# Two-sequence transformer trunk with attention, feed-forward and convolution layers

A Trainium2 kernel in Tile, and a series of changes to it. Each change is traced through the code, then its result is given.

The kernel carries 768 tokens (sequences of 512 and 256) through a trunk of attention, feed-forward and convolution layers. Most matmul operands are split into a high and a low float32r part, and `product` adds three PE matmuls per block in PSUM. In `mixer_attention` every piece of work is declared as an `Op` with an engine, a modelled cost and predecessors; `plan.order()` list-schedules these operations and `tc.manual_schedule` emits them in that order. A `Box` stands for one tile of a tag: `ring` hands the users of the tile `bufs` turns earlier to the new tile, and `first` makes the new tile's opening operation wait for them. Tile adds the semaphores and gives each tile its slot at its first write, so the order of the plan has to agree with the lifetimes that Tile sees.

## The inputs

The reference program's inputs, by name, type and shape:

~~~text
x_prompt: float32 [1, 512, 1024]
x_sample: float32 [1, 256, 1024]
p_prompt: float32 [2, 1, 512, 256]
p_sample: float32 [2, 1, 256, 256]
rel_bias: float32 [32, 16]
attn_w_qkv: float32 [1, 1024, 1536]
attn_w_o: float32 [1, 1024, 1024]
attn_sink: float32 [1, 16]
conv_w_in: float32 [1, 1024, 3072]
conv_w: float32 [1, 3, 1024]
conv_w_out: float32 [1, 1024, 1024]
mlp_w_up: float32 [2, 1024, 4096]
mlp_w_down: float32 [2, 4096, 1024]
ple_w_gate: float32 [2, 1024, 1024]
ple_w_proj: float32 [2, 256, 1024]
norm_mix: float32 [2, 1024]
norm_mlp: float32 [2, 1024]
norm_ple: float32 [2, 1024]
final_norm: float32 [1024]
~~~

## The kernel

This version passes the check below. Parts that the changes do not touch are left out, as marked.

~~~python
from contextlib import ExitStack
import numpy as np
import concourse.bass as bass
import concourse.tile as tile
from concourse import mybir
from concourse._compat import with_exitstack
from concourse.masks import make_identity
F32 = mybir.dt.float32
F32R = mybir.dt.float32r
AF = mybir.ActivationFunctionType
ALU = mybir.AluOpType
PSUM = bass.MemoryType.PSUM
DRAM = bass.MemoryType.DRAM
P = 128
D = 1024
KB = D // P
SEQS = (512, 256)
T = sum(SEQS)
HEADS, KV, HD = 16, 4, 64
REP = HEADS // KV
FF = 4096
EPS = 1e-6
NEG = -1e30
CH = 1024
BM, BS, BO, BT, BL = 1, 3, 1, 2, 5
NA = 2
import os
PRINT = None
FG = 4
NG = FF // (FG * P)
H = T // 2
SKEW = 511
ROWS = 32
EXP_LN = "natural_log_exp_and_others"
BACC = dict(dynamic_dma_scratch_size=512)
@with_exitstack
def trunk_kernel(ctx: ExitStack, tc: tile.TileContext, a: dict, out: bass.AP):
    nc = tc.nc
    act, dve, pe = nc.scalar, nc.vector, nc.tensor
    const = ctx.enter_context(tc.tile_pool(name="const", bufs=1))
    main = ctx.enter_context(tc.tile_pool(name="main", bufs=1))
    slots = ctx.enter_context(tc.tile_pool(name="slots", bufs=1))
    wp = ctx.enter_context(tc.tile_pool(name="wp", bufs=2))
    stat = ctx.enter_context(tc.tile_pool(name="stat", bufs=1))
    dram = ctx.enter_context(tc.tile_pool(name="dram", bufs=1, space=DRAM))
    tmp, turn, shift = None, 0, 0
    vec = const.tile([P, 7 * KB + 3 * KB], F32, name="vec")
    def gain(i, m):
        return vec[:, i * KB + m : i * KB + m + 1]
    def tap(t, m):
        return vec[:, (7 + t) * KB + m : (7 + t) * KB + m + 1]
    sink = const.tile([P, HEADS], F32, name="sink")
    nsink = const.tile([P, HEADS], F32, name="nsink")
    ident = const.tile([P, P], F32, name="ident")
    make_identity(nc, ident[:])
    ones32 = const.tile([P, P], F32, name="ones32")
    dve.memset(ones32[:], 1.0)
    ones = const.tile([P, P], F32R, name="ones")
    dve.tensor_copy(ones[:], ones32[:])
    eps = const.tile([P, 1], F32, name="eps")
    dve.memset(eps[:], EPS)
    def split(hi, lo, src):
        first = act.activation(hi, src, AF.Copy)
        dve.tensor_tensor(lo, src, hi.bitcast(F32), ALU.subtract)
        return first.ins
    def fetch(src):
        raw = wp.tile([P, CH], F32, name="wraw", bufs=3)
        nc.sync.dma_start(raw[:, : src.shape[1]], src)
        return raw
    def weight(src, n, raw=None, tag="w"):
# ... lines 71 to 74 left out
        hi, lo = (pool.tile([P, CH], F32R, tag=f"{tag}{p}", name=f"{tag}{p}", bufs=bufs) for p in ("hi", "lo"))
        split(hi[:, :m], lo[:, :m], raw[:, :m])
        return blocks(hi[:, :m], n), blocks(lo[:, :m], n)
    BANKS = {"A": 4, "C": 2, "B": 2}
    def bank(tag, name):
        return psum.tile([P, 512], F32, tag=tag, name=name, bufs=BANKS[tag])
# ... lines 81 to 86 left out
    def both(name="mm", tag=None):
        return [t[:, :H] for t in fresh(name, 2, tag)]
    def pieces(ps):
        return [(t, H * i, H * i + H) for i, t in enumerate(ps)]
    def group2(ps, terms, first=True, last=True):
        n = len(terms)
        for i, (wh, wl, xh, xl) in enumerate(terms):
# ... lines 94 to 110 left out
    def slot(i, name, dt=F32R, n=T):
        return (slots if i < 32 else more).tile([P, n], dt, tag=f"S{i}", name=name)
    def big(name, dt=F32):
        nonlocal turn
        if more is None:
            return tmp.tile([P, T], dt, tag="t", name=name)
        turn += 1
        return tmp.tile([P, T], dt, tag=f"q{turn % 6}", name=name, bufs=1)
# ... lines 119 to 122 left out
    def blocks(t, n):
        m = t.shape[1] // n
        return [t[:, i * m : (i + 1) * m] for i in range(n)]
    class Norm:
        n = T
        def __init__(self, i, name, places, acc, rstd=None):
            self.i, self.name, self.places, self.rplace = i, name, places, rstd
            self.xs = [], []
            self.acc = slot(acc, f"acc_{name}", F32)[:, : self.n]
# ... lines 132 to 146 left out
        def temp(self, name, dt=F32):
            if more is not None:
                return big(name, dt)[:, : self.n]
            return tmp.tile([P, T], dt, tag="n", name=name, bufs=3)[:, : self.n]
# ... lines 151 to 161 left out
        def sum_squares(self, psum, also=None, parts=None, tag=None):
# ... lines 163 to 169 left out
            if more is None:
                t = psum.tile([P, 1024], F32, tag="mm", name="ss")
# ... lines 172 to 182 left out
        def rstd_steps(self, psum, ss=None):
# ... lines 184 to 193 left out
            def root():
                act.activation(y, ln, AF.Exp, scale=-0.5)
            def square():
                act.activation(ln, y, AF.Square)
            def newton():
                dve.scalar_tensor_tensor(v, ln, -0.5, v, ALU.mult, ALU.mult)
            def result():
                if self.rplace is None:
                    self.r = stat.tile([P, n], F32, tag="rstd", name=f"rstd_{self.name}")[:]
# ... lines 203 to 208 left out
        def __init__(self, i, name, places, aside, acc, rstd=None):
            super().__init__(i, name, places, acc, rstd)
            self.free, self.x12 = list(places), list(aside)
            self.xs = {k: {} for k in (*QS7.values(), "x12")}
        def place(self):
            return slot(self.free.pop(0), "xs7")
# ... lines 215 to 242 left out
        def __init__(self, q1, q2, places, xs, m):
            self.q1, self.q2, self.places, self.xs, self.m = q1, q2, places, xs, m
        def keep(self, t, names):
            for j, k in enumerate(names):
                self.xs[k][self.m] = tuple(p[:, j * H : j * H + H] for p in t)
# ... lines 248 to 255 left out
        def high(self, i):
            t = [slot(self.places[2 * i + p], "t7") for p in range(2)]
            act.activation(t[0][:], (self.q1, self.q2)[i][:], AF.Copy)
            self.keep(t, (("t1", "t3"), ("t4", "t2"))[i])
            self.t = self.t + [t] if i else [t]
        def low(self, i):
            hi, lo = self.t[i]
            dve.tensor_tensor(lo[:], (self.q1, self.q2)[i][:], hi[:].bitcast(F32), ALU.subtract)
# ... lines 264 to 291 left out
    class Weights7:
        def __init__(self, src1, src2, plain=False):
            self.plain = plain
            self.raw = [fetch(src1), fetch(src2)]
            self.w, self.parts, self.due = {}, {}, set()
            if not plain:
                self.s = [more.tile([P, CH], F32, tag=f"sum{i}", name="sum", bufs=1) for i in range(2)]
# ... lines 299 to 306 left out
        def high(self, group):
            self.due.add(group)
            names = self.GROUPS[group]
            if group in ("s32", "s14"):
                src = self.s[group == "s14"][:]
            else:
                src = self.raw[group != "direct"][:, CH - 512 * len(names) :]
            n = len(names) * 512
            if group == "s32" or (self.plain and group == "direct"):
                tag = "z"
            else:
                tag = "v" if group == "w22" else None
            if tag is None:
                hi, lo = (wp.tile([P, CH], F32R, name=f"w{p}", bufs=2) for p in ("hi", "lo"))
            else:
                hi, lo = (more.tile([P, n], F32R, tag=f"{tag}{p}", name=f"{tag}{p}", bufs=1) for p in ("hi", "lo"))
            act.activation(hi[:], src, AF.Copy)
            self.parts[group] = hi, lo, src
            for i, k in enumerate(names):
                c = slice(512 * i, 512 * i + 512)
                self.w[k] = hi[:, c], lo[:, c]
        def low(self, group):
# ... lines 329 to 332 left out
            dve.tensor_tensor(lo[:], src, hi[:].bitcast(F32), ALU.subtract)
        def split(self, group):
            self.high(group)
            self.low(group)
        GROUPS = {
# ... lines 338 to 343 left out
    def product7(ps, w, key, xs, start, step=P, col=0):
# ... lines 345 to 348 left out
        for i, (a, b) in enumerate(terms):
            pe.matmul(ps, lhsT=a, rhs=b, start=start and i == 0, stop=i == len(terms) - 1, skip_group_check=True)
    pj = [dram.tile([KB, P, T], F32, name=f"pj{l}") for l in range(2)]
    class Op:
        def __init__(self, engine, cost, run, after, behind, tail):
            self.engine, self.cost, self.run, self.tail = engine, cost, run, tail
            self.after, self.behind = after, behind
            self.start = self.reach = None
    class Plan:
        OWN = {"PE": 0.0, "ACT": 0.13, "DVE": 0.12, "POOL": 0.1, "SP": 0.0}
        OTHER = {"PE": 0.22, "ACT": 0.15, "DVE": 0.14, "POOL": 0.3, "SP": 0.1}
        def __init__(self):
            self.ops, self.users, self.turns, self.last, self.opened, self.closed = [], {}, {}, {}, {}, set()
        def op(self, engine, cost, run, after=(), uses=(), behind=(), lands=None):
            flat = []
            for d in after:
                flat.extend(d if isinstance(d, (list, tuple)) else [d])
            o = Op(engine, cost, run, [d for d in flat if d is not None], list(behind), lands)
            for key in uses:
                assert key not in self.closed, key
                self.users.setdefault(key, []).append(o)
                if key in self.opened and self.opened[key] not in o.after:
                    o.behind.append(self.opened[key])
            self.ops.append(o)
            return o
        def take(self, key):
            self.opened.pop(key, None)
            self.closed.add(key)
            return self.users.pop(key, [])
        def ring(self, tag, bufs):
            n = self.turns.get(tag, 0)
            self.turns[tag] = n + 1
            return (tag, n), self.take((tag, n - bufs))
        def done(self, d, engine):
            if d.tail is not None:
                return d.landed
            return d.start + d.cost + (self.OWN if d.engine == engine else self.OTHER)[d.engine]
        def order(self):
            after = {id(o): 0 for o in self.ops}
            nexts = {id(o): [] for o in self.ops}
            for o in self.ops:
                for d in o.after + o.behind:
                    nexts[id(d)].append(o)
                after[id(o)] = len(o.after) + len(o.behind)
            for o in reversed(self.ops):
                tail = o.tail if o.tail is not None else self.OTHER[o.engine]
                o.reach = o.cost + max((n.reach + (tail if o in n.after else 0.0) for n in nexts[id(o)]), default=0.0)
            free = {e: 0.0 for e in self.OWN}
            waiting = {e: [] for e in self.OWN}
            pipe = 0.0
            def offer(o):
                o.ready = max(
                    [self.done(d, o.engine) for d in o.after] + [d.start for d in o.behind], default=0.0
                )
                waiting[o.engine].append(o)
            for o in self.ops:
                if after[id(o)] == 0:
                    offer(o)
            out = []
            while any(waiting.values()):
                best = None
                for e, os in waiting.items():
                    if os:
                        t = max(free[e], min(o.ready for o in os))
                        o = max((o for o in os if o.ready <= t), key=lambda o: o.reach)
                        if best is None or t < best[0]:
                            best = t, o
                t, o = best
                waiting[o.engine].remove(o)
                o.start = t
                free[o.engine] = t + o.cost
                if o.tail is not None:
                    pipe = max(pipe, t + o.cost + 1.7) + o.tail
                    o.landed = pipe + 0.3
                out.append(o)
                for n in nexts[id(o)]:
                    after[id(n)] -= 1
                    if after[id(n)] == 0:
                        offer(n)
            assert len(out) == len(self.ops)
            return out
    class Box:
        pass
    def mixer_attention():
        nonlocal tmp
        s1 = ExitStack()
        psum = s1.enter_context(tc.tile_pool(name="psA", bufs=1, space=PSUM))
        ap = s1.enter_context(tc.tile_pool(name="attn", bufs=2))
        tmp = s1.enter_context(tc.tile_pool(name="tmpA", bufs=3))
        KHI, KLO, QS = (0, 1, 4, 8), (2, 3, 5, 9), (6, 7, 14, 15, 10, 11, 12, 13)
        PB = {"mm0": 1, "mm1": 1, "S": BS, "O": BO, "PT": BT}
        W0 = SEQS[0]
        LW = 3 * P + 1
        plan = Plan()
        op = plan.op
        def A(n):
            return 0.095 + 0.00084 * n
        def V(n):
            return 0.067 + 0.00104 * n
        MM = {512: 0.2275, 256: 0.12}
        def new(tag, bufs, make):
# ... lines 450 to 453 left out
            return box
        def first(box, engine, cost, run, after=(), uses=(), lands=None):
            def start():
                box.t = box.make()
                run()
            behind = [box.ahead.op] if box.ahead is not None else []
            box.op = op(engine, cost, start, [box.free, *after], [box.key, *uses], behind, lands)
            plan.opened[box.key] = box.op
            return box.op
        def bank(tag, name="mm"):
            return new(tag, PB[tag], lambda: psum.tile([P, 512], F32, tag=tag, name=name, bufs=PB[tag]))
        def temp(tag, name, dt=F32):
            return new(tag, 3, lambda: tmp.tile([P, T], dt, tag=tag, name=name, bufs=3))
        def place(i, name, dt=F32R):
            return new(f"S{i}", 1, lambda: slot(i, name, dt))
        def dma(box, src, n, after=(), uses=(), queue="SP"):
            def run():
                d, s = src()
                (nc.sync if queue == "SP" else act).dma_start(d, s)
            lands = n / 400e3
            if box is not None and box.op is None:
                return first(box, queue, 0.46, run, after, uses, lands)
            return op(queue, 0.46, run, after, uses, lands=lands)
        def fetched(src):
            n = src.shape[1]
            raw = new("wraw", 3, lambda: wp.tile([P, CH], F32, name="wraw", bufs=3))
            raw.n = n
            raw.landed = [dma(raw, lambda: (raw.t[:, :n], src), P * 4 * n, uses=())]
            return raw
        def pair_tiles():
            box = new("w", 2, None)
            box.make = lambda: [wp.tile([P, CH], F32R, name=n, bufs=2) for n in ("whi", "wlo")]
            return box
        def prepared(raw, n):
            w, m = pair_tiles(), raw.n
            def high():
                act.activation(w.t[0][:, :m], raw.t[:, :m], AF.Copy)
                w.parts = blocks(w.t[0][:, :m], n), blocks(w.t[1][:, :m], n)
            def low():
                dve.tensor_tensor(w.t[1][:, :m], raw.t[:, :m], w.t[0][:, :m].bitcast(F32), ALU.subtract)
            hi = first(w, "ACT", A(m), high, [raw.landed], [raw.key])
            lo = op("DVE", V(m), low, [hi], [w.key, raw.key])
            w.ready = [hi, lo]
            w.keys = [w.key]
            return w
        def product(ps, w, xs, o, n, col=0, ks=None, start=True, stop=True, prev=None):
            ks = range(len(xs)) if ks is None else ks
            for i, k in enumerate(ks):
                def run(i=i, k=k):
                    c = slice(col, col + P)
                    wh, wl = w.parts[0][k][:, c], w.parts[1][k][:, c]
                    xh, xl = (p[:, o : o + n] for p in xs[k].parts())
                    for j, (a_, b_) in enumerate(((wh, xh), (wh, xl), (wl, xh))):
                        pe.matmul(
                            ps.t[:, :n],
                            lhsT=a_,
                            rhs=b_,
                            start=start and i == 0 and j == 0,
                            stop=stop and i == len(ks) - 1 and j == 2,
                        )
                args = "PE", 3 * MM[n], run, [w.ready, xs[k].ready, prev], [ps.key, *w.keys, *xs[k].keys]
# ... lines 515 to 519 left out
        def halves(w, xs, tags, col=0):
            o, out = 0, []
            for tag, n in zip(tags, SEQS):
                ps = bank(tag)
                out.append((ps, o, n, product(ps, w, xs, o, n, col)))
                o += n
            return out
        def split_op(hi, lo, src, n, ready, keys):
            def high():
                act.activation(hi.t[:, :n], src()[:, :n], AF.Copy)
            def low():
                dve.tensor_tensor(lo.t[:, :n], src()[:, :n], hi.t[:, :n].bitcast(F32), ALU.subtract)
            h = first(hi, "ACT", A(n), high, ready, keys)
            return h, first(lo, "DVE", V(n), low, [h], [*keys, hi.key])
        def block_of(hi, lo, ops):
            b = Box()
            b.keys, b.ready = [hi.key, lo.key], list(ops)
            b.parts = lambda: (hi.t, lo.t)
            return b
        x = []
        def pair(j, name, dt=F32):
            return new(f"x{j}", 1, lambda: main.tile([P, 2, T], dt, tag=f"x{j}", name=name))
# ... lines 542 to 547 left out
        ET = mybir.EngineType
        wide = first(ones512, "DVE", 0.45, widen)
        rb = new("rb", 1, lambda: ap.tile([32, HEADS], F32, name="rb", bufs=1))
        oh = new("bias", 4, lambda: ap.tile([32, 512], F32, tag="bias", name="oh", bufs=4))
        mk = new("bias", 4, lambda: ap.tile([HEADS, 512], F32, tag="bias", name="mk", bufs=4))
        p0 = [temp("t", "p") for _ in range(2)]
        w0 = new("wraw", 3, lambda: wp.tile([P, CH], F32, name="wraw", bufs=3))
# ... lines 555 to 566 left out
        w1 = fetched(a["proj"][0, 1])
        vec_in = dma(None, lambda: (vec[:], a["vec"][:]), 40960)
        x_in = []
        for m in range(KB):
            if m % 2 == 0:
                x.append(pair(m // 2, "x_in"))
            b = x[m // 2]
            x_in.append(dma(b, lambda b=b, m=m: (b.t[:, m % 2, :], a["x"][m]), 393216, uses=[] if m % 2 == 0 else [b.key]))
        wk = fetched(a["w_k"][0])
        sink_in = dma(None, lambda: (sink[:], a["sink"][:].broadcast_to([P, HEADS])), 8192)
        for u, v in zip(DMAS := [got[0][0], w0.landed[0], got[1][0], w0.landed[1], w1.landed[0], vec_in, *x_in, wk.landed[0], sink_in], DMAS[1:]):
            v.behind.append(u)
        def dummy(n):
            def run():
                for _ in range(n):
                    pe.matmul(warm.t[:], lhsT=ones[:], rhs=ones512.t[:, :512], start=True, stop=True)
            return run
        d0 = first(warm, "PE", 3 * 0.45, dummy(3), [wide], [ones512.key])
        bp = bank("PT", "bp")
        bps = first(
            bp, "PE", 1.0,
            lambda: pe.matmul(bp.t[:HEADS, :], lhsT=rb.t[:], rhs=oh.t[:], start=True, stop=True),
            [rb_in, oh_in, d0], [rb.key, oh.key],
        )
        brow = temp("t", "brow")
        rowed = first(
            brow, "DVE", V(512),
            lambda: dve.scalar_tensor_tensor(brow.t[:HEADS, :512], bp.t[:HEADS, :], -1.0, mk.t[:], ALU.mult, ALU.subtract),
            [bps, mk_in], [bp.key, mk.key],
        )
        turned = op("DVE", 0.1, lambda: dve.tensor_scalar(nsink[:], sink[:], -1.0, None, ALU.mult), [sink_in])
        d1 = op("PE", 3 * 0.3, dummy(3), [bps], [warm.key, ones512.key])
        wt = pair_tiles()
        wt.keys, wt.ready = [wt.key], []
        part0 = []
        for k in range(2):
            c = slice(512 * k, 512 * k + 512)
            hi, lo = place(10 + k, "p0h"), place(12 + k, "p0l")
            def wh(c=c, k=k):
                act.activation(wt.t[0][:, c], w0.t[:, c], AF.Copy)
                wt.parts = [blocks(t[:], 2) for t in wt.t]
            def wl(c=c):
                dve.tensor_tensor(wt.t[1][:, c], w0.t[:, c], wt.t[0][:, c].bitcast(F32), ALU.subtract)
            if k == 0:
                h = first(wt, "ACT", A(512), wh, [w0.landed[0]], [w0.key])
                ph = first(hi, "DVE", 0.5, lambda hi=hi: dve.tensor_copy(hi.t[:], p0[0].t[:]), [got[0]], [p0[0].key])
            else:
                h = op("ACT", A(512), wh, [w0.landed[1]], [wt.key, w0.key])
                ph = first(hi, "ACT", A(T), lambda hi=hi: act.activation(hi.t[:], p0[1].t[:], AF.Copy), [got[1]], [p0[1].key])
            pl = first(
                lo, "DVE", V(T),
                lambda hi=hi, lo=lo, k=k: dve.tensor_tensor(lo.t[:], p0[k].t[:], hi.t[:].bitcast(F32), ALU.subtract),
                [ph], [hi.key, p0[k].key],
            )
            l = op("DVE", V(512), wl, [h], [wt.key, w0.key])
            part0.append(block_of(hi, lo, [ph, pl, h, l]))
        w1 = prepared(w1, 2)
        def stored(t, l, m, ops):
            dma(None, lambda: (pj[l][m], t.t[:]), 393216, ops, [t.key])
        def projected(l, m, w, part, t, tags, vector):
            ops = []
            for ps, o, n, last in halves(w, part, tags, m % 4 * P):
                def run(ps=ps, o=o, n=n):
                    dst, src = t.t[:, o : o + n], ps.t[:, :n]
                    if vector:
                        dve.tensor_copy(dst, src)
                    else:
                        act.activation(dst, src, AF.Copy)
                e, c = ("DVE", V(n)) if vector else ("ACT", A(n))
                ops.append((first if o == 0 else lambda _, *z: op(*z))(t, e, c, run, [last], [ps.key] + ([t.key] if o else [])))
            stored(t, l, m, ops)
        HT = (("mm0", "mm1"), ("PT", "PT"), ("S", "S"))
        xs, acc, sqs = [], place(0, "acc", F32), []
        for m in range(KB):
            t = new("L", BL, lambda: ap.tile([P, 2 * LW], F32, tag="L", name="L", bufs=BL)[:, :T])
            projected(0, m, (wt, w1)[m // 4], part0, t, HT[m % 3], m in (2, 5))
            b, hi, lo = x[m // 2], place(16 + m, "xs_mix0"), place(24 + m, "xs_mix0")
            def xin(m=m, b=b):
                return b.t[:, m % 2, :]
            def high(m=m, hi=hi, xin=xin):
                act.activation(hi.t[:], xin(), AF.Copy, scale=gain(0, m))
            def low(m=m, hi=hi, lo=lo, xin=xin):
                dve.scalar_tensor_tensor(lo.t[:], xin(), gain(0, m), hi.t[:].bitcast(F32), ALU.mult, ALU.subtract)
            h = first(hi, "ACT", A(T) + 0.09, high, [x_in[m], vec_in], [b.key])
            l = first(lo, "DVE", V(T) + 0.06, low, [h], [b.key, hi.key])
            xs.append(block_of(hi, lo, [h, l]))
            if m == 0:
                added = first(acc, "ACT", A(T), lambda xin=xin: act.activation(acc.t[:], xin(), AF.Square), [x_in[m]], [b.key])
            else:
                sq = temp("n", "sq")
                s = first(sq, "ACT", A(T), lambda xin=xin, sq=sq: act.activation(sq.t[:], xin(), AF.Square), [x_in[m]], [b.key])
                added = op(
                    "DVE", V(T), lambda sq=sq: dve.tensor_tensor(acc.t[:], acc.t[:], sq.t[:], ALU.add),
                    [added, s], [acc.key, sq.key],
                )
        wk = prepared(wk, KB)
        skew = dram.tile([HEADS, (ROWS + 1) * SKEW], F32, name="skew")
        skewed = dma(
            None,
            lambda: (
                skew[:, : ROWS * SKEW].rearrange("h (i m) -> h i m", i=ROWS),
                brow.t[:HEADS, None, :SKEW].broadcast_to([HEADS, ROWS, SKEW]),
            ),
            1046528 * 3, [rowed], [brow.key],
        )
        kps = halves(wk, xs, ("PT", "PT"))
        ah, al = temp("n", "ah", F32R), temp("n", "al", F32R)
        split = split_op(ah, al, lambda: acc.t, T, [added], [acc.key])
        sso = []
        for o, n in ((0, W0), (W0, SEQS[1])):
            ps = bank("S", "ss")
            def run(ps=ps, o=o, n=n):
                for i, z in enumerate((ah, al)):
                    pe.matmul(ps.t[:, :n], lhsT=ones[:], rhs=z.t[:, o : o + n], start=i == 0, stop=i == 1)
            sso.append((ps, o, n, first(ps, "PE", 2 * MM[n], run, [split], [ah.key, al.key])))
        v, ln, y = (temp("n", name) for name in ("v", "ln", "y"))
        vs, lns = [], []
        for i, (ps, o, n, last) in enumerate(sso):
            f = first if i == 0 else lambda _, *z: op(*z)
            vs.append(f(v, "DVE", V(n), lambda ps=ps, o=o, n=n: dve.tensor_scalar(
                v.t[:, o : o + n], ps.t[:, :n], 1.0 / D, EPS, ALU.mult, ALU.add), [last], [ps.key] + ([v.key] if i else [])))
            lns.append(f(ln, "ACT", A(n), lambda ps=ps, o=o, n=n: act.activation(
                ln.t[:, o : o + n], ps.t[:, :n], AF.Ln, scale=1.0 / D, bias=eps[:]), [last], [ps.key] + ([ln.key] if i else [])))
        root = first(y, "ACT", A(T), lambda: act.activation(y.t[:], ln.t[:], AF.Exp, scale=-0.5), [lns], [ln.key])
        sq2 = op("ACT", A(T), lambda: act.activation(ln.t[:], y.t[:], AF.Square), [root], [ln.key, y.key])
        newton = op("DVE", V(T), lambda: dve.scalar_tensor_tensor(
            v.t[:], ln.t[:], -0.5, v.t[:], ALU.mult, ALU.mult), [vs, sq2], [v.key, ln.key])
        r = new("rstd", 1, lambda: stat.tile([P, T], F32, tag="rstd", name="rstd_mix0"))
        rstd = first(r, "DVE", V(T), lambda: dve.scalar_tensor_tensor(
            r.t[:], v.t[:], 1.5, y.t[:], ALU.add, ALU.mult), [newton], [v.key, y.key])
        rc = new("rc", 1, lambda: ap.tile([P, T // P], F32, name="rc", bufs=1))
        rt = bank("O", "rt")
        def columns():
            for n in range(T // P):
                pe.transpose(rt.t[:, n : n + 1], r.t[0:1, n * P : (n + 1) * P], ident[0:1, 0:1])
        tr = first(rt, "PE", 0.4, columns, [rstd, d1], [r.key])
        rcs = first(rc, "DVE", 0.1, lambda: dve.tensor_copy(rc.t[:], rt.t[:, : T // P]), [tr], [rt.key])
        def scaled(ps, t, neg, tag):
            ops = []
            for i, (b, o, n, last) in enumerate(ps):
                def run(b=b, o=o, n=n):
                    if neg:
                        dve.scalar_tensor_tensor(
                            t.t[:, o : o + n], b.t[:, :n], -(HD**-0.5), r.t[:, o : o + n], ALU.mult, ALU.mult
                        )
                    else:
                        dve.tensor_tensor(t.t[:, o : o + n], b.t[:, :n], r.t[:, o : o + n], ALU.mult)
# ... lines 714 to 719 left out
        def keys(c, ps, tag):
            parts = scaled(ps, temp(tag, "kt"), False, tag)
            for j in range(2):
                g = 2 * c + j
                for kept, places, (part, ready) in ((khh, KHI, parts[0]), (kll, KLO, parts[1])):
                    dst = kept[g] = place(places[g], "kk")
                    dst.ready = []
                    for i in range(2):
                        def ends(dst=dst, part=part, i=i, j=j):
                            return (
                                dst.t[64 * i : 64 * i + 64, :].bitcast(F32),
                                part.t[64 * j : 64 * j + 64, :].bitcast(F32),
                            )
                        dst.ready.append(dma(dst, ends, 196608, [ready], [part.key] + ([dst.key] if i else [])))
        def queries(c, w, tags, tag):
            parts = scaled(halves(w, xs, tags), temp(tag, "qt"), True, tag)
            for j in range(2):
                h = 2 * c + j
                dst = qst[h] = place(QS[h % 8], "q")
                dst.ready = []
                for i, (part, ready) in enumerate(parts):
                    def ends(dst=dst, part=part, i=i, j=j):
                        return (
                            dst.t[64 * i : 64 * i + 64, :].bitcast(F32),
                            part.t[64 * j : 64 * j + 64, :].bitcast(F32),
                        )
                    dst.ready.append(dma(dst, ends, 196608, [ready], [part.key] + ([dst.key] if i else [])))
        wq = [prepared(fetched(a["w_q"][0]), KB)]
        keys(0, kps, "t")
        wv = []
        wq.append(prepared(fetched(a["w_q"][1]), KB))
        raws = [fetched(a["w_v"][:, o : min(o + T, 2 * CH)]) for o in (0, T, 2 * T)]
        queries(0, wq[0], ("mm0", "mm1"), "n")
        for i, raw in enumerate(raws):
            hi, lo = place((4, 8, 10)[i], "wvh"), place((5, 9, 11)[i], "wvl")
            h, l = split_op(hi, lo, lambda raw=raw: raw.t, raw.n, [raw.landed], [raw.key])
            for j in range(raw.n // 256):
                b = Box()
                b.parts = lambda hi=hi, lo=lo, j=j: [t.t[:, 256 * j : 256 * j + 256] for t in (hi, lo)]
                b.ready, b.keys = [h, l], [hi.key, lo.key]
                wv.append(b)
        queries(1, wq[1], ("S", "S"), "t")
        vv = ap.tile([P, T // P, KV, 2, HD], F32R, name="vv", bufs=1)
        vready = {}
# ... lines 764 to 766 left out
                def run(k=k):
                    xh, xl = (t[:, n * P : (n + 1) * P] for t in xs[k].parts())
                    wh, wl = wv[k].parts()
                    pe.matmul(ps.t[:, :256], lhsT=xh, rhs=wh, start=k == 0, stop=False)
                    pe.matmul(ps.t[:, :256], lhsT=xh, rhs=wl, start=False, stop=False)
                    pe.matmul(ps.t[:, :256], lhsT=xl, rhs=wh, start=False, stop=k == KB - 1)
# ... lines 773 to 778 left out
            def src():
                return ps.t[:, :256].rearrange("p (g d) -> p g d", g=KV)
            def high():
                act.activation(hi, src(), AF.Copy, scale=rc.t[:, n : n + 1])
            def low():
                dve.scalar_tensor_tensor(lo, src(), rc.t[:, n : n + 1], hi.bitcast(F32), ALU.mult, ALU.subtract)
# ... lines 785 to 789 left out
        def load_bias(g):
            biases[g] = []
            for hp in range(2):
                b = new("bias", 4, lambda: ap.tile([P, 2, 384], F32, name="bias", bufs=4))
# ... lines 794 to 804 left out
        def attend(g, n, lo_blk, hi_blk):
# ... lines 806 to 810 left out
            mn = new("mn", 2, lambda: ap.tile([P, REP], F32, name="mn"))
            sm = new("sm", 2, lambda: ap.tile([P, REP], F32, name="sm"))
            lg, sums = [], []
            for h in range(REP):
                hp, j = divmod(h, 2)
                H_ = REP * g + h
                if j == 0:
                    L = new("L", BL, lambda: ap.tile([P, 2 * LW], F32, tag="L", name="L", bufs=BL).rearrange(
# ... lines 819 to 822 left out
                L = lg[hp]
                S = bank("S", "S")
# ... lines 825 to 839 left out
                def exponent(L=L, j=j, h=h):
                    act.activation(L.t[:, j, : 1 + w], L.t[:, j, : 1 + w], AF.Exp, bias=mn.t[:, h : h + 1], scale=-1.0,
                                   accum_out=sm.t[:, h : h + 1])
# ... lines 843 to 856 left out
            O = bank("O", "O")
            last = None
            for b in range(nk):
# ... lines 860 to 868 left out
                ph = new("ph", 2, lambda: ap.tile([P, 512], F32R, name="ph", bufs=2))
                pl = new("pl", 2, lambda: ap.tile([P, 512], F32R, name="pl", bufs=2))
# ... lines 871 to 873 left out
                def pv(b=b, part=None, i=0):
                    vb = vv[:, k0 + b, g, :, :].rearrange("p a d -> p (a d)")
                    pe.matmul(O.t[:], lhsT=vb, rhs=part.t[:], start=b == 0 and i == 0, stop=b == nk - 1 and i == 1)
                for i, (part, ready) in enumerate(((ph, hi), (pl, lo))):
                    run = lambda b=b, part=part, i=i, pv=pv: pv(b, part, i)
                    if last is None:
                        last = first(O, "PE", 0.2275, run, [ready, vready[k0 + b]], [part.key])
                    else:
                        last = op("PE", 0.2275, run, [ready, last, vready[k0 + b]], [O.key, part.key])
            ot = new("ot", 1, lambda: ap.tile([64, 512], F32, name="ot", bufs=1))
            o_ = first(ot, "ACT", A(512), lambda: act.activation(ot.t[:], O.t[64:128, :], AF.Copy), [last], [O.key])
            for j in range(2):
                def joined(j=j):
                    dst = heads[g].t[64 * j : 64 * j + 64, :, n * P : (n + 1) * P]
                    top = O.t[0:64, :].rearrange("p (c j q) -> p c j q", c=2, j=2)[:, :, j, :]
                    bot = ot.t[:].rearrange("p (c j q) -> p c j q", c=2, j=2)[:, :, j, :]
                    dve.tensor_tensor(dst, top, bot, ALU.add)
                args = "DVE", V(256), joined, [o_, last]
                if n == 0 and j == 0:
                    hparts[g] = [first(heads[g], *args, [O.key, ot.key])]
                else:
                    hparts[g].append(op(*args, [O.key, ot.key, heads[g].key]))
        khh_, kll_ = khh, kll
        def group_of_heads(g):
            heads[g] = pair(g, "heads")
            lo_blk = 0
            for s in SEQS:
                hi_blk = lo_blk + s // P
                for n in range(lo_blk, hi_blk):
                    attend(g, n, lo_blk, hi_blk)
                lo_blk = hi_blk
        def split_heads(g):
            for i in range(2):
                hi, lo = place(16 + 2 * g + i, "aos"), place(24 + 2 * g + i, "aos")
                ops = split_op(hi, lo, lambda i=i: heads[g].t[:, i, :], T, hparts[g], [heads[g].key])
                aos[2 * g + i] = block_of(hi, lo, ops)
        def load_part(ms):
            for m in ms:
                xa[m] = place(m, "xa", F32)
                xa[m].ready = [dma(xa[m], lambda m=m: (xa[m].t[:], a["x"][m]), 393216)]
        def output_part(m, w, n, col=0):
            ops = []
            for ps, o, e, last in halves(w, [aos[k] for k in range(n)], ("mm0", "mm1"), col):
                def run(ps=ps, o=o, e=e):
                    dve.tensor_tensor(xa[m].t[:, o : o + e], xa[m].t[:, o : o + e], ps.t[:, :e], ALU.add)
                op("DVE", V(e), run, [last, xa[m].ready], [ps.key, xa[m].key])
        def unit(c, tag):
            queries(c, prepared(fetched(a["w_q"][c]), KB), ("mm0", "mm1"), tag)
        def second_keys():
            keys(1, halves(prepared(fetched(a["w_k"][1]), KB), xs, ("mm0", "mm1")), "t")
# ... lines 924 to 928 left out
                def high(k=k, raw=raw):
                    act.activation(ps[0].t[:, k, :], raw.t[:, :T], AF.Copy)
                def low(k=k, raw=raw):
                    dve.tensor_tensor(ps[1].t[:, k, :], raw.t[:, :T], ps[0].t[:, k, :].bitcast(F32), ALU.subtract)
# ... lines 933 to 971 left out
            output_part(m, prepared(fetched(a["w_o1"][m - 4]), 6), 6)
        split_heads(3)
        with s1:
            with tc.manual_schedule(engines={ET.Activation, ET.PE, ET.DVE, ET.SP, ET.Pool}):
                for o in plan.order():
                    o.run()
            if PRINT:
                PRINT(plan)
        return [xa[m].t for m in range(KB)], tuple([aos[k].parts()[p][:] for k in range(KB)] for p in range(2))
    xa, aos = mixer_attention()
    psum = ctx.enter_context(tc.tile_pool(name="ps", bufs=8, space=PSUM))
    more = ctx.enter_context(tc.tile_pool(name="more", bufs=1))
    tmp = ctx.enter_context(tc.tile_pool(name="tmpB", bufs=1))
    pairs = [main.tile([P, 2, T], F32, tag=f"x{j}", name="x") for j in range(KB // 2)]
    def x(m, o=0, n=T):
        return pairs[m // 2][:, m % 2, o : o + n]
    def add(m, ps, src=None):
        src = x(m) if src is None else src
        for t, o, e in pieces(ps):
            dve.tensor_tensor(x(m)[:, o:e], src[:, o:e], t, ALU.add)
    PAIRED = [m + i for m in range(KB // 2) for i in (0, KB // 2)]
    def project_add(w, first, src, norm, behind):
        for i, m in enumerate(PAIRED):
            ps = both()
            group2(ps, terms_of(weight(w[m], KB) if i else first, src))
            add(m, ps)
            norm.block(m, x(m))
            behind(i)
    def up_chunk(l, u):
        f = 4 * (u // 2) + u % 2
        return Weights7(a["up"][l, f], a["up"][l, f + 2], plain=u < PLAIN[l])
    PLAIN = 2, 2
    def run(steps, n=None):
        for _ in range(len(steps) if n is None else n):
            steps.pop(0)()
# ... lines 1007 to 1020 left out
    def first_chunk(chunk, norm, early):
        w = []
        def behind(i):
            if i == 4:
                w.append(chunk(0))
# ... lines 1026 to 1035 left out
    ET = mybir.EngineType
    def second_inputs(places):
        part = [], []
        ws = []
        def behind(i):
            if i < 2:
                raw = fetch(a["p"][1, :, i, :])
# ... lines 1043 to 1151 left out
        def rectified(t, src, o, e, op):
            dve.scalar_tensor_tensor(t[:, o:e], src, 0.0, r[:, o:e], op, ALU.mult)
        def squared(t):
            act.activation(t[:], t[:], AF.Square)
# ... lines 1156 to 1158 left out
            def squares():
                for y in order:
                    squared(y)
# ... lines 1162 to 1233 left out
            def y22(self, a, p):
                self.y1, self.y2 = big("y1"), big("y2")
                dve.tensor_tensor(self.y2[:, H:], a, p, ALU.add)
            def y11(self, c):
                rectified(self.y1, c, 0, H, ALU.max)
            def y21(self, d, p):
                dve.tensor_tensor(self.y2[:, :H], d, p, ALU.add)
                rectified(self.y2, self.y2[:], 0, T, ALU.min)
            def y12(self, a):
                rectified(self.y1, a, H, T, ALU.max)
# ... lines 1244 to 1251 left out
            def products(ts, key, start):
                for s, t in enumerate(ts):
                    product7(t, w, key, xg, start, 2 * P, s * P)
# ... lines 1255 to 1259 left out
            def added(dst, o, src, op):
                for t, f in zip(dst, src):
                    dve.tensor_tensor(t[:, o : o + H], t[:, o : o + H], f, op)
# ... lines 1263 to 1342 left out
    def gated(l, m, gp, r, o, n, nxt, places):
# ... lines 1344 to 1352 left out
        return xb
    def ple(norm, nxt, places, behind):
        r = None
        for i, m in enumerate(PAIRED):
# ... lines 1357 to 1376 left out
        def product(fin, m):
            return gate(ws[m], norm.xs, fin.o, fin.n)
        def block(fin, m, gp=None):
            return gated(1, m, gp or product(fin, m), r, fin.o, fin.n, fin, prs)
# ... lines 1381 to 1408 left out
    def conv_chunk(n):
        m = 2 * (n // 3) + (KB, 2 * KB, 0)[n % 3]
        return Weights7(a["w_in"][m], a["w_in"][m + 1], plain=n < 2)
    def mixer_conv(norm, w, w1, early, nxt, wide, held, yplaces, hplaces, lplaces, behind):
        xs = norm.xs
        s0, s1 = SEQS
# ... lines 1415 to 1442 left out
            def first(i):
                act.activation(ts[i][:, :n1], zs[i][:, :n1], AF.Copy, scale=tap(0, m + i))
# ... lines 1445 to 1462 left out
            def __init__(self, kind):
                self.kind = kind
# ... lines 1465 to 1469 left out
            def y11(self, c):
                into(self.kind, 0, c, 0, H)
# ... lines 1472 to 1478 left out
            def y12(self, a):
                into(self.kind, 0, a, H, T)
# ... lines 1481 to 1488 left out
            def sums(kind, i):
                for o in (1, 0):
                    into(kind, i, ps[kind][i][o], H * o, H * o + H)
# ... lines 1492 to 1549 left out
        def __init__(self, o, n, acc, rstd):
            self.o, self.n = o, n
            super().__init__(6, f"final{o}", (), acc, rstd)
# ... lines 1553 to 1608 left out
    def cols(w):
        k, m = w.shape
        return c(w.reshape(k // P, P, m // P, P).transpose(2, 1, 0, 3).reshape(m // P, P, k))
# ... lines 1612 to 1646 left out
def kernel(**inputs):
# ... lines 1648 to 1651 left out
    for name, v in _layout(inputs).items():
        arrays[f"in_{name}"] = v
        args[name] = nc.dram_tensor(f"in_{name}", v.shape, mybir.dt.from_np(v.dtype), kind="ExternalInput").ap()
    out = nc.dram_tensor("out", (KB, P, T), F32, kind="ExternalOutput").ap()
# ... lines 1656 to 1662 left out
~~~

## The check

Each version is built for the chip and then run in the instruction-level simulator with its race detector on. The run must end, and the outputs must be finite and agree with the reference within bounds. A version can fail by a data race (a PSUM bank conflict among them), a semaphore race, a deadlock, NaN or inf, wrong values, a read of memory that it has not written, or a refusal by the build. The simulator fills memory that was never written with NaN and refuses most reads of bytes that still belong to an earlier tile. Tile gives a tile its slot at its first write; tiles of one tag take their slots in the order in which the code first writes them, while other ready work may be reordered; a deadlock over slots is found when the kernel is built.

## Change 1, to the kernel above

~~~diff
--- before.py
+++ after.py
@@ -659,6 +659,7 @@
                     "DVE", V(T), lambda sq=sq: dve.tensor_tensor(acc.t[:], acc.t[:], sq.t[:], ALU.add),
                     [added, s], [acc.key, sq.key],
                 )
+        wk_in = wk.landed[0]
         wk = prepared(wk, KB)
         skew = dram.tile([HEADS, (ROWS + 1) * SKEW], F32, name="skew")
         skewed = dma(
@@ -667,8 +668,9 @@
                 skew[:, : ROWS * SKEW].rearrange("h (i m) -> h i m", i=ROWS),
                 brow.t[:HEADS, None, :SKEW].broadcast_to([HEADS, ROWS, SKEW]),
             ),
-            1046528 * 3, [rowed], [brow.key],
+            1046528 * 4, [rowed], [brow.key],
         )
+        skewed.behind.append(wk_in)
         kps = halves(wk, xs, ("PT", "PT"))
         ah, al = temp("n", "ah", F32R), temp("n", "al", F32R)
         split = split_op(ah, al, lambda: acc.t, T, [added], [acc.key])
@@ -678,7 +680,7 @@
             def run(ps=ps, o=o, n=n):
                 for i, z in enumerate((ah, al)):
                     pe.matmul(ps.t[:, :n], lhsT=ones[:], rhs=z.t[:, o : o + n], start=i == 0, stop=i == 1)
-            sso.append((ps, o, n, first(ps, "PE", 2 * MM[n], run, [split], [ah.key, al.key])))
+            sso.append((ps, o, n, first(ps, "PE", 2 * MM[n], run, [split, kps[1][3]], [ah.key, al.key])))
         v, ln, y = (temp("n", name) for name in ("v", "ln", "y"))
         vs, lns = [], []
         for i, (ps, o, n, last) in enumerate(sso):
~~~

The change raises the modelled transfer time of `skewed`, places it behind the load of `wk`, and makes each sum-of-squares matmul also wait for the last key-projection product. Two things are to be checked: whether the graph that `plan.order()` sorts stays free of cycles through the `kps` and `ss` banks, and whether `brow` keeps its `t` slot until `skewed` has read it.

`kps = halves(wk, xs, ("PT", "PT"))` stands before the `ss` loop, so `kps[1][3]`, the last product of the 256-column half, already exists when `[split, kps[1][3]]` names it. That product waits for `wk`, for the `xs` splits, which scale by `gain(0, m)` and not by `rstd`, and for earlier `PT` users. The `ss` tiles take tag `S` and `rt` takes tag `O`. `keys(0, kps, "t")` reads the `kps` banks through `r`, after `ss`, but no `kps` product waits for that read. The path runs one way: `kps`, `ss`, `rstd`, `scaled`.

`wk_in` is the load saved before `wk` is rebound, and it too is declared before `skewed`, so the second new edge also points backwards. The users of `brow` are `rowed` and `skewed`. `self.take((tag, n - bufs))` hands both to the tile three `t` turns later, which must follow them. No `t` tile is declared between `brow` and `skewed`, and `1046528 * 4` only feeds the plan's modelled times and priorities.

Verdict: it passes the check.

Result: the version passed the check.

## Change 2, to the kernel above

~~~diff
--- before.py
+++ after.py
@@ -358,14 +358,13 @@
         OWN = {"PE": 0.0, "ACT": 0.13, "DVE": 0.12, "POOL": 0.1, "SP": 0.0}
         OTHER = {"PE": 0.22, "ACT": 0.15, "DVE": 0.14, "POOL": 0.3, "SP": 0.1}
         def __init__(self):
-            self.ops, self.users, self.turns, self.last, self.opened, self.closed = [], {}, {}, {}, {}, set()
+            self.ops, self.users, self.turns, self.last, self.opened = [], {}, {}, {}, {}
         def op(self, engine, cost, run, after=(), uses=(), behind=(), lands=None):
             flat = []
             for d in after:
                 flat.extend(d if isinstance(d, (list, tuple)) else [d])
             o = Op(engine, cost, run, [d for d in flat if d is not None], list(behind), lands)
             for key in uses:
-                assert key not in self.closed, key
                 self.users.setdefault(key, []).append(o)
                 if key in self.opened and self.opened[key] not in o.after:
                     o.behind.append(self.opened[key])
@@ -373,12 +372,12 @@
             return o
         def take(self, key):
             self.opened.pop(key, None)
-            self.closed.add(key)
             return self.users.pop(key, [])
         def ring(self, tag, bufs):
             n = self.turns.get(tag, 0)
             self.turns[tag] = n + 1
-            return (tag, n), self.take((tag, n - bufs))
+            key = tag, n % bufs
+            return key, self.take(key)
         def done(self, d, engine):
             if d.tail is not None:
                 return d.landed
@@ -588,13 +587,6 @@
             lambda: pe.matmul(bp.t[:HEADS, :], lhsT=rb.t[:], rhs=oh.t[:], start=True, stop=True),
             [rb_in, oh_in, d0], [rb.key, oh.key],
         )
-        brow = temp("t", "brow")
-        rowed = first(
-            brow, "DVE", V(512),
-            lambda: dve.scalar_tensor_tensor(brow.t[:HEADS, :512], bp.t[:HEADS, :], -1.0, mk.t[:], ALU.mult, ALU.subtract),
-            [bps, mk_in], [bp.key, mk.key],
-        )
-        turned = op("DVE", 0.1, lambda: dve.tensor_scalar(nsink[:], sink[:], -1.0, None, ALU.mult), [sink_in])
         d1 = op("PE", 3 * 0.3, dummy(3), [bps], [warm.key, ones512.key])
         wt = pair_tiles()
         wt.keys, wt.ready = [wt.key], []
@@ -660,6 +652,13 @@
                     [added, s], [acc.key, sq.key],
                 )
         wk = prepared(wk, KB)
+        brow = temp("t", "brow")
+        rowed = first(
+            brow, "DVE", V(512),
+            lambda: dve.scalar_tensor_tensor(brow.t[:HEADS, :512], bp.t[:HEADS, :], -1.0, mk.t[:], ALU.mult, ALU.subtract),
+            [bps, mk_in], [bp.key, mk.key],
+        )
+        turned = op("DVE", 0.1, lambda: dve.tensor_scalar(nsink[:], sink[:], -1.0, None, ALU.mult), [sink_in])
         skew = dram.tile([HEADS, (ROWS + 1) * SKEW], F32, name="skew")
         skewed = dma(
             None,
~~~

The change keys each ring entry by its turn modulo `bufs`, drops the `closed` set and its assert, and declares `brow`, `rowed` and `turned` after the projection loop. Two things are to be checked: whether `rowed` reads `bp` before a later `PT` tile takes its slot, and whether every use declared under a repeated key is ordered against the tile it touches.

`PB` gives tag `PT` 2 slots. Counting its turns from `bp` as 0, `HT` sends m = 1, 4 and 7 there as turns 1-2, 3-4 and 5-6, all declared before `rowed`. When turn 2 repeats the key of `bp`, `take` returns only `bps`, so the plan lets turn 2 take that slot after `bps` alone. Tile frees that slot only after its reader, `rowed`.

`rowed` then names `bp.key`, now the key of turn 6. `o.behind.append(self.opened[key])` places it behind turn 6's first product instead of ahead of turn 2, and no assert refuses the use.

In the emitted order `bp` holds one slot and turn 1 the other. Turn 2's first product needs `bps` and `part0[0]`, and its `reach` runs through turns 4 and 6 to `rowed` and `skewed`; turn 1's copy needs both of its products and 0.22 more, so turn 2 is written while turn 1 is live. Turn 2 waits for a slot. Turn 1's copy is emitted after it, and likely waits for work that stands behind it on PE. `bp` waits for `rowed`, `rowed` is emitted after turn 6's first product and so likely stands on DVE behind work that needs products behind turn 2 on PE, and turn 6 stands behind turn 2. The circle is closed with 2 of 2 slots held.

Verdict: it deadlocks.

Result: the version deadlocked.

~~~text
DeadlockException: Deadlock detected!
Tile mm_218 (needed by I-219, InstMatmult from kernel.py::506) is waiting for a slot of tag 'PT' of pool 'psA' (bufs=2); all of that tag's slots are held by bp_129, mm_186.
If the tiles on a line above must be live at the same time, raise bufs= for their tag or give some of them another tag.
  line 1655, in kernel: with tile.TileContext(nc) as tc:
~~~

## Change 3, on top of change 1

~~~diff
--- before.py
+++ after.py
@@ -659,7 +659,6 @@
                     "DVE", V(T), lambda sq=sq: dve.tensor_tensor(acc.t[:], acc.t[:], sq.t[:], ALU.add),
                     [added, s], [acc.key, sq.key],
                 )
-        wk_in = wk.landed[0]
         wk = prepared(wk, KB)
         skew = dram.tile([HEADS, (ROWS + 1) * SKEW], F32, name="skew")
         skewed = dma(
@@ -670,7 +669,6 @@
             ),
             1046528 * 4, [rowed], [brow.key],
         )
-        skewed.behind.append(wk_in)
         kps = halves(wk, xs, ("PT", "PT"))
         ah, al = temp("n", "ah", F32R), temp("n", "al", F32R)
         split = split_op(ah, al, lambda: acc.t, T, [added], [acc.key])
~~~

The change removes `wk_in` and the edge that placed `skewed` behind the load of `wk`, leaving `rowed` as its stated predecessor. Two things are to be checked: whether the write of `brow` completes before `skewed` reads it wherever the plan issues that transfer, and whether the `wk` data lands before `prepared` splits it without that edge.

`skewed` still lists `[rowed]` in its `after`, and `order` offers an operation only when `after[id(n)] == 0`, so `rowed` is emitted first. `rowed` writes `brow.t[:HEADS, :512]`; the transfer reads `:SKEW`, 511 of those 512 columns on the same 16 rows. Both touch one tile, so Tile makes the DMA wait for the DVE write. A wait at the head of SP cannot close a circle, because everything `rowed` needs was emitted before `skewed`.

The split of `wk` is `first(w, "ACT", A(m), high, [raw.landed], [raw.key])`, and `low` follows `hi`. `raw.landed` holds the load itself, so the split waits for its data wherever `skewed` is issued. The removed edge ran from the load to `skewed` and was never among the predecessors of `prepared`.

The Trainium skill's page "DMA: Bandwidth & Descriptors" says that two DMAs on one queue are not ordered and that the full completion count marks landed data. These two transfers share no bytes, and each consumer waits for its own producer.

Verdict: it passes the check.

Result: the version passed the check.
